# A change to a kernel

A Trainium2 kernel in raw Bass. Each change is traced through the code before it is run; then its result is given, and at the end why.

## The inputs

From the reference program:

~~~python
D_MODEL = 1024
BATCH = 1
SEQ = 256
DEPTH = 2
DEC_BATCH = 8
DEC_SEQ = 8
PAST_LEN = 2048
PAGE_SIZE = 128
HEAD_DIM = 64
ROT_DIM = HEAD_DIM // 4
ROPE_THETA = 500000.0
DIL_PAIRS = ((128, 1), (512, 4), (2048, 16))
N_GROUPS_A = 3
HEADS_PER_GROUP_A = 4
A_OUT = HEADS_PER_GROUP_A * HEAD_DIM
N_HEADS_B = 8
N_KV_B = 2
GQA_B = N_HEADS_B // N_KV_B
WINDOW_B = 128
B_Q = N_HEADS_B * HEAD_DIM
B_KV = N_KV_B * HEAD_DIM
IN_COLS = N_GROUPS_A * 3 * A_OUT + B_Q + 2 * B_KV + 2 * D_MODEL
D_FF = ((8 * D_MODEL // 3 + 127) // 128) * 128
BLK = 128
NORM_EPS = 1e-6
NEG = -1e30
SCALE = HEAD_DIM ** -0.5
kernel_name = "hybrid_dilated_sinkgqa_macaron_decode_step"
_drawn_inputs = setup_inputs
def setup_inputs(seed: int = 0) -> dict:
    key = jax.random.key(seed)
    ks = iter(jax.random.split(key, 24))
    f32 = jnp.float32
    def nrm(shape, scale):
        return jax.random.normal(next(ks), shape, f32) * scale
    def gain(shape):
        return 1.0 + 0.05 * jax.random.normal(next(ks), shape, f32)
    inp = {}
    inp["x_prompt"] = nrm((BATCH, SEQ, D_MODEL), 1.0)
    inp["x_sample"] = nrm((DEC_BATCH, DEC_SEQ, D_MODEL), 1.0)
    inp["cache_a1"] = nrm((DEPTH, DEC_BATCH, min(DIL_PAIRS[0][0], PAST_LEN), 2, HEADS_PER_GROUP_A, HEAD_DIM), 1.0)
    inp["cache_a2"] = nrm((DEPTH, DEC_BATCH, min(DIL_PAIRS[1][0], PAST_LEN), 2, HEADS_PER_GROUP_A, HEAD_DIM), 1.0)
    inp["cache_a3"] = nrm((DEPTH, DEC_BATCH, min(DIL_PAIRS[2][0], PAST_LEN), 2, HEADS_PER_GROUP_A, HEAD_DIM), 1.0)
    inp["cache_b"] = nrm((DEPTH, DEC_BATCH, min(WINDOW_B, PAST_LEN), 2, N_KV_B, HEAD_DIM), 1.0)
    inp["norm_ffn1"] = gain((DEPTH, D_MODEL))
    inp["ffn1_gate"] = nrm((DEPTH, D_MODEL, D_FF), D_MODEL ** -0.5)
    inp["ffn1_up"] = nrm((DEPTH, D_MODEL, D_FF), D_MODEL ** -0.5)
    inp["ffn1_down"] = nrm((DEPTH, D_FF, D_MODEL), D_FF ** -0.5)
    inp["norm_mix"] = gain((DEPTH, D_MODEL))
    inp["w_in"] = nrm((DEPTH, D_MODEL, IN_COLS), D_MODEL ** -0.5)
    inp["sinks"] = nrm((DEPTH, N_HEADS_B), 0.5)
    inp["w_branch_a"] = nrm((DEPTH, A_OUT, D_MODEL), A_OUT ** -0.5)
    inp["w_branch_b"] = nrm((DEPTH, B_Q, D_MODEL), B_Q ** -0.5)
    inp["w_out"] = nrm((DEPTH, D_MODEL, D_MODEL), D_MODEL ** -0.5)
    inp["norm_ffn2"] = gain((DEPTH, D_MODEL))
    inp["ffn2_gate"] = nrm((DEPTH, D_MODEL, D_FF), D_MODEL ** -0.5)
    inp["ffn2_up"] = nrm((DEPTH, D_MODEL, D_FF), D_MODEL ** -0.5)
    inp["ffn2_down"] = nrm((DEPTH, D_FF, D_MODEL), D_FF ** -0.5)
    inp["norm_final"] = gain((D_MODEL,))
    return inp
def setup_inputs(seed=0):
    import zlib
    import numpy as np
    out = dict(_drawn_inputs(seed))
    spreads = {}
    factors = {'sinks': 8.0}
    for name, (base, spread) in spreads.items():
        noise = np.random.default_rng([zlib.crc32(name.encode()), seed]).standard_normal(out[name].shape)
        drawn = base * np.exp(spread * noise) if base else spread * noise
        out[name] = __import__('jax').numpy.asarray(drawn.astype(out[name].dtype))
    for name, factor in factors.items():
        out[name] = (out[name] * factor).astype(out[name].dtype)
    return out
~~~

## The kernel

This version passes the check below. Parts that the changes do not touch are left out, as marked.

~~~python
from contextlib import ExitStack
import numpy as np
import concourse.bass as bass
from concourse import mybir
F32 = mybir.dt.float32
F32R = mybir.dt.float32r
ALU = mybir.AluOpType
ACT = mybir.ActivationFunctionType
P = 128
DEPTH = 2
D = 1024
SEQ = 256
NB, NT = 8, 8
TOK = SEQ + NB * NT
HD = 64
KD = D // P
F = ((8 * D // 3 + 127) // 128) * 128
KF = F // P
DILS = ((128, 1), (512, 4), (2048, 16))
NG = len(DILS)
SCALE = HD ** -0.5
EPS = 1e-6
NEG = -1e30
HALF = 32
CT = 13
WIN = 128
UT = 8
RAW = 4
RING = 4
DN_TILES = (6, 5, 6, 5)
DN_K0 = (0, 6, 11, 17)
BR_TILES = 6
W_OUT_AHEAD = 6
N_IN = 40
U_GU = (0, 132)
U_DN = (44, 176)
U_IN, U_BR, U_WO = 76, 116, 124
NU = 208
LOADS = (("x", 0), ("a", 0), ("x", 1), ("a", 1), ("x", 2), ("b", 0), ("x", 3), ("b", 1), ("w", 2), ("w", 3))
XPARTS = 4
LOAD_AFTER = {("b", 0): 0, ("b", 1): 1, ("w", 2): 2}
YPARTS = ((0, 1), (1, 3), (3, 5), (5, 6))
YPOOL = (6, 7)
IDLE_GAP = 3
HALF_UNIT = UT // 2 * P
START_RUNS = ((0, (0, 1)), (0, (2, 3)), (1, (0, 1, 2, 3)), (0, (4, 5)), (0, (6, 7)), (1, (4, 5, 6, 7)))
WARM = 14
TILE_C = 80
R_GU, R_DN = (0, 68), (44, 112)
R_BR, R_WO = 52, 60
NR = 120
COLS = [("q", _g, _c) for _c in range(2) for _g in range(NG)]
# ... lines 53 to 57 left out
KV_UNITS = [u for u, c in enumerate(COLS) if c[0] in "kv"]
K_UNITS = [u for u in KV_UNITS if COLS[u][0] == "k"]
QK_UNITS = [u for u, c in enumerate(COLS) if c[0] in "qk"]
G_UNITS = [u for u, c in enumerate(COLS) if c[0] in ("ga", "gb")]
def qk_slot(kind, g, c):
    if g == 3:
        return 0 if kind == "k" else 1 + c
    return (5 if kind == "q" else 11) + 2 * g + c
def v_slot(g, c):
    return 6 if g == 3 else 2 * g + c
ITEMS = [("A", 0, 0), ("A", 0, 1), ("A", 1, 0), ("A", 1, 1), ("SA", 0, 0), ("SA", 1, 0)]
ITEMS += [("B", _c, _t) for _c in range(2) for _t in range(2)] + [("SB", 0, 0)]
NI = len(ITEMS)
SA0 = ITEMS.index(("SA", 0, 0))
SINKED = [i for i, _i in enumerate(ITEMS) if _i[0] in ("B", "SB")]
KV_RING = 5
KST = 3
T1 = 3
QK_GATES, QK_GATE0 = 12, 5
ROWS_LATER = 3
N_KV = 4 * CT
K_FULL = (0, CT, CT + 1)
N_QM = CT + 2
BLOCKS = (((0, 0), (0, 1), (1, 0), (2, 0)), ((1, 1), (2, 1), (0, 0), (0, 1)))
NBK = 4
def tokens(parity):
    return slice(parity, SEQ, 2)
BEATS = {10: "S0", 12: "T0 S1", 15: "T1 O0 S2", 18: "T2 O1 S3", 21: "T3 O2 S4", 24: "T4 O3 S5",
         26: "T5 O4 S6", 28: "T6 O5 S7", 30: "T7 O6 S8", 32: "T8 O7 S9", 34: "T9 O8 S10", 36: "T10 O9", 38: "O10"}
TILES = {10: 4, 12: 4, 15: 5, 18: 5, 21: 4, 23: 4, 26: 4, 28: 4, 30: 5, 32: 4, 34: 4, 36: 5}
FILL_Q = 6
# ... lines 89 to 127 left out
INNER_ROWS = {}
STEPS = mixer_steps()
OUT_ORDER = [n for _k, n in STEPS if _k == "W"]
S_EVENTS = [n for _k, n in STEPS if _k == "S" and ITEMS[n][0] != "SA"]
T_EVENTS = [n for _k, n in STEPS if _k == "T"]
assert len(OUT_ORDER) == NI and len([_k for _k, _n in STEPS if _k in "KV"]) == N_KV
def before(kind, step):
    return sum(k == kind for k, _ in STEPS[:STEPS.index(step)])
def cache_load_places():
    at, last = {}, 0
    for kind, n in STEPS:
        if kind == "U":
            last = n
        if kind in ("K", "V"):
            at[n] = last
    return [8 + n for n in range(KV_RING)] + [min(at[n - KV_RING] + 7, 55) for n in range(KV_RING, N_KV)]
KV_PLACE = cache_load_places()
C_COS, C_SIN = 0, TOK
C_MA = 2 * TOK
C_MB = C_MA + NG * SEQ
C_SA = C_MB + SEQ
N_SA = NG * (P + HALF)
C_SB = C_SA + N_SA
N_SB = P + HALF
C_ID = C_SB + N_SB
N_C = C_ID + P
def constants():
# ... lines 155 to 158 left out
    pos = np.concatenate([np.arange(SEQ), np.tile(2048 + np.arange(NT), NB)]).astype(np.float32)
# ... lines 160 to 172 left out
    b, t = (np.arange(P) // HALF)[:, None], (np.arange(P) % NT)[:, None]
    r = np.arange(P)[None, :]
    nb, s = (np.arange(HALF) // NT)[None, :], (np.arange(HALF) % NT)[None, :]
    for g, (win, dil) in enumerate(DILS):
        row = r if g == 0 else t % dil + dil * r
        ok = (row >= t) & (row <= win + t)
        c[:, C_SA + g * P:C_SA + (g + 1) * P] = np.where(ok, 0, NEG)
        ok = (nb == b) & (s <= t) & ((t - s) % dil == 0)
        o = C_SA + NG * P + g * HALF
        c[:, o:o + HALF] = np.where(ok, 0, NEG)
    c[:, C_SB:C_SB + P] = np.where(r > t, 0, NEG)
    c[:, C_SB + P:C_SB + N_SB] = np.where((nb == b) & (s <= t), 0, NEG)
    c[:, C_ID:C_ID + P] = np.eye(P, dtype=np.float32)
    return c
BK_KV = 2
BK_THIRD = 4
BK_ROWS = 6
BK_S = 3
BK_T = 5
BK_O = 7
BK_DN = 4
BK_WO = 5
BK_BR = ((3, 4), (0, 1))
def build(nc, a):
    ctx = ExitStack()
    with ctx:
        def sb(name, shape, dt=F32, where=ctx):
            return where.enter_context(nc.sbuf_tensor(name, shape, dt))
        def sem(name):
            return ctx.enter_context(nc.semaphore(name))
        const = sb("const", [P, N_C])
        ones = sb("ones", [P, P])
        eps = sb("eps", [P, 1])
        gains = sb("gains", [P, 3 * DEPTH + 1, KD])
        sinks = sb("sinks", [P, DEPTH, 10])
        x = sb("x", [P, KD, TOK])
        zs = sb("zs", [P, 2, TOK])
        xhi = sb("xhi", [P, KD, TOK], F32R)
        xlo = sb("xlo", [P, KD, TOK], F32R)
        sq = sb("sq", [P, 2, TOK])
        ssq = sb("ssq", [P, TOK])
        ones_r = sb("ones_r", [P, P], F32R)
        ssq_hi = sb("ssq_hi", [P, TOK], F32R)
        ssq_lo = sb("ssq_lo", [P, TOK], F32R)
        rms = sb("rms", [P, TOK])
        rinv = sb("rinv", [P, TOK])
        raw = sb("raw", [P, RAW, UT * P])
        whi = sb("whi", [P, RING, UT * P], F32R)
        wlo = sb("wlo", [P, RING, UT * P], F32R)
        with ExitStack() as ffn:
            act_hi = sb("act_hi", [P, KF, TOK], F32R, ffn)
# ... lines 224 to 229 left out
        gate_mem = sb("gate", [P, 2 * KD - QK_GATES, TOK])
        ohi = sb("ohi", [P, BR_TILES, TOK], F32R)
        olo = sb("olo", [P, BR_TILES, TOK], F32R)
        with ExitStack() as att:
            kvc = sb("kvc", [P, KV_RING, NB * P], F32, att)
# ... lines 235 to 256 left out
        with ExitStack() as out_mem:
            mhi = sb("mhi", [P, KD, TOK], F32R, out_mem)
            mlo = sb("mlo", [P, KD, TOK], F32R, out_mem)
            ma = sb("ma", [P, 2, TOK], F32, out_mem)
            mb = sb("mb", [P, 2, TOK], F32, out_mem)
        qm = qm_mem[:, 0:4 * N_QM * 6 * NT].rearrange("p (b j n) -> p b j n", b=4, j=N_QM)
        sh = sq[:, 0, :]
        sq0, xg = wide, wide
        pm = qm_mem[:, :].rearrange("p (f b i n) -> p f b i n", f=2, b=4, i=CT)
        ps = ctx.enter_context(nc.psum_tensor("ps", [P, 8, 512], F32))
# ... lines 267 to 281 left out
        unit_used = sem("unit_used")
        taken = sem("taken")
        silu_done = sem("silu_done")
        prod_done = sem("prod_done")
# ... lines 286 to 331 left out
        mab_done = sem("mab_done")
        mhi_done = sem("mhi_done")
        mlo_done = sem("mlo_done")
# ... lines 335 to 339 left out
        def at(v):
            return bass.ds(v, 1)
        def plain(eng):
            eng.sem_inc(passed, 1)
        def gate(k):
            return qk[:, QK_GATE0 + k, :] if k < QK_GATES else gate_mem[:, k - QK_GATES, :]
        def unit_out(n):
            return ps[:, BK_THIRD if n == 2 else n % 2, 0:TOK]
        def segments(i):
            kind, _, t = ITEMS[i]
            return {"B": (P * (t + 1), 4), "A": (NBK * P, 2), "SB": (N_SB, 4), "SA": (N_SA, 1)}[kind]
        def segment(i, s):
            w = segments(i)[0]
            return e[:, s * w:(s + 1) * w]
        def out_place(i, o):
            kind, c, t = ITEMS[i]
            if kind == "B":
                return (o[:, 2 + 2 * c:4 + 2 * c, t * P:(t + 1) * P],
                        ps[:, BK_O, 0:2 * P].rearrange("p (c n) -> p c n", c=2))
            if kind == "A":
                return o[:, c, tokens(t)], ps[:, BK_O, 0:P]
            return (o[:, 2:6, SEQ:TOK].rearrange("p c (b n) -> p b c n", b=NB),
                    ps[:, BK_O, 0:2 * P].rearrange("p (b c n) -> p b c n", b=NB, c=4))
        def out_halves(half, hh, o):
            r = slice(HD * hh, HD * (hh + 1))
            s0 = SEQ + HALF * half
            src = ps[r, BK_O, 0:2 * (P + 2 * NT)].rearrange("p (c n) -> p c n", c=2)[:, :, 0:P]
            src = src.rearrange("p c (b x) -> p c b x", b=4)[:, :, :, NT * hh:NT * (hh + 1)]
            return o[r, 0:2, s0:s0 + HALF].rearrange("p c (b n) -> p c b n", b=4), src
        def skips_first_rows(u):
            kind, g, _ = COLS[u]
            return kind == "k" and g in (0, 3)
        def new_rows(g, c):
            return vnew[HALF * g:HALF * (g + 1), :, c * P:(c + 1) * P] if g < NG else vnb[:, :, :]
        def new_place(first, count):
            return BK_T + 1, slice(first * P, (first + count) * P)
        def score_wait(eng, L, i):
            eng.wait_ge(s_scores, L * len(S_EVENTS) + S_EVENTS.index(i) + 1)
        def transposed(i):
            return T_EVENTS.index(i) + 1
        def wait_item_out(eng, L, i):
            eng.wait_ge(s_pv, L * NI + OUT_ORDER.index(i) + 1)
        def k_stores(s):
            return len(K_UNITS[s::KST])
        def kvc_wait(eng, L, n):
            s = n % KV_RING
            per_layer = (N_KV - s + KV_RING - 1) // KV_RING
            eng.wait_ge(kvc_in[s], (L * per_layer + n // KV_RING + 1) * 16)
        def strided(ap, offset, dims):
            return bass.AP(tensor=ap.tensor, offset=ap.offset + offset, ap=[list(ap.ap[0])] + [list(d) for d in dims])
        @block.sync
        def _(sp):
# ... lines 392 to 400 left out
            def load_at(L, base, i, step, s, src, tiles):
                sp.wait_ge(wlo_done, L * NU + i * step + base + s + 1)
                sp.dma_start(raw[:, (base + s) % RAW, 0:tiles * P], src).then_inc(raw_in[(base + s) % RAW], 16)
            def one(ap):
                return ap.rearrange("o p n -> (o p) n")
            def ffn_loads(L, f):
                wg, wu, wd = (a[f"ffn{f + 1}_{k}"] for k in ("gate", "up", "down"))
                def group(i, copy):
                    for s in range(4):
                        w = (wg, wu)[s % 2]
                        load_at(L, U_GU[f], i, 4, s, one(w[at(L * KF + 2 * i + s // 2), :, :]), UT)
                        if copy is not None:
                            rows = slice(s * P // 4, (s + 1) * P // 4)
                            sp.dma_start(one(big_o[at(L), at(copy), f, rows, :].rearrange("l b k n -> (l b) k n")),
                                         one(big[at(L), at(copy), f, rows, :].rearrange("l b k n -> (l b) k n")))\
                                .then_inc(copy_out, 16)
# ... lines 417 to 466 left out
            def mixer_loads(L):
                w_in, w_br, w_out = a["w_in"], a["w_branch"], a["w_out"]
                for v in range(N_IN + 2 * KD):
# ... lines 470 to 475 left out
                    if v == 8:
                        sp.wait_ge(unit_used, L * NU + RING + U_IN)
                        sp.dma_start(vb[:, :, :], vpre_b(L)).then_inc(vb_in, 16)
                        sp.dma_start(kb[:, :], one(a["kcache_b"][at(L), :, :])).then_inc(kb_in, 16)
# ... lines 480 to 504 left out
            def vpre_b(L):
                return a["vcache_b"][at(L), :, :, :].rearrange("l p b f -> (l p) b f")
# ... lines 507 to 535 left out
        def _(pe):
            def product(out, slot, tile, hi, lo, first, last):
                w0, w1 = (w[:, slot, tile * P:(tile + 1) * P] for w in (whi, wlo))
                pe.matmul(out, w0, hi, start=first, stop=False)
                pe.matmul(out, w0, lo, start=False, stop=False)
                return pe.matmul(out, w1, hi, start=False, stop=last)
            def sum_squares(n):
                pe.wait_ge(ssqlo_done, n)
                pe.matmul(ps[:, BK_O, 0:TOK], ones_r[:, :], ssq_hi[:, :], start=True, stop=False)
                pe.matmul(ps[:, BK_O, 0:TOK], ones_r[:, :], ssq_lo[:, :], start=False, stop=True).then_inc(ms_ready, 1)
# ... lines 546 to 574 left out
            def ffn_products(L, f):
                def gate_up(i, units):
                    for s in units:
                        pe.wait_ge(wlo_done, L * NU + i * 4 + U_GU[f] + s + RAW + 1)
                        pe.wait_ge(taken, L * NR + i * 4 + R_GU[f] + s + 1)
                        for k in range(KD):
                            mm = product(ps[:, s, 0:TOK], s, k, xhi[:, k, :], xlo[:, k, :], k == 0, k == KD - 1)
                        mm.then_inc(unit_used, 1)
                def unit_by_halves(s):
                    for k in range(KD):
                        if k == 0:
                            pe.wait_ge(half_lo, s + 1)
                        elif k == KD // 2:
                            pe.wait_ge(wlo_done, RAW + s + 1)
                        mm = product(ps[:, s, 0:TOK], s, k, xhi[:, k, :], xlo[:, k, :], k == 0, k == KD - 1)
                    mm.then_inc(unit_used, 1)
                def first_gate_up(s):
                    pe.wait_ge(taken, L * NR + R_GU[f] + s + 1)
                    return ps[:, s, 0:TOK]
                def down(i, first):
                    for o in range(2):
                        pe.wait_ge(taken, L * NR + i * 2 + R_DN[f] + o + RING - 1)
                        for s in range(4):
                            pe.wait_ge(wlo_done, L * NU + i * 8 + U_DN[f] + 4 * o + s + RAW + 1)
                            for n in range(DN_TILES[s]):
                                k = DN_K0[s] + n
                                if first and o == 0:
                                    pe.wait_ge(actlo_done, L * 2 * KF + f * KF + 2 + k + 1)
                                mm = product(ps[:, BK_DN + o, 0:TOK], s, n, act_hi[:, k, :], act_lo[:, k, :],
                                             k == 0, k == KF - 1)
                            mm.then_inc(unit_used, 1)
# ... lines 606 to 619 left out
            def mixer_products(L):
# ... lines 621 to 745 left out
                    def q(b, j, c):
                        return qm[:, b, j, 2 * NT * c:2 * NT * c + HALF]
# ... lines 748 to 771 left out
                def cached_values(n):
                    half, i = divmod(n - 2 * CT, CT)
                    kvc_wait(pe, L, n)
                    if half == 1 and i == 0:
                        pe.wait_ge(osb_done, L * 2 + 1)
                    for b in range(4):
                        mm = pe.matmul(ps[HALF * b:HALF * (b + 1), BK_KV, 2 * P * half:2 * P * (half + 1)],
                                       pm[:, half, b, i, :],
                                       kvc[:, n % KV_RING, 2 * P * b:2 * P * (b + 1)],
                                       start=False, stop=i == CT - 1, skip_group_check=True)
                    mm.then_inc(kvc_used, 1)
                def output_rows(i):
                    pe.wait_ge(osb_done, L * 2 + ITEMS[i][1] + 1)
                    pe.wait_ge(s_olo, L * NI + OUT_ORDER.index(i))
                    for c in range(2):
                        mm = pe.transpose(ps[:, BK_O, c * P:(c + 1) * P], osb[:, c * P:(c + 1) * P], ident)
                    mm.then_inc(s_pv, 1)
# ... lines 789 to 810 left out
                for kind, n in STEPS:
                    if kind == "U" and n == 0:
                        first_units(L, U_IN, L * 3 + 1, lambda s: ps[:, s, 0:TOK])
                    elif kind == "U" and n > 1:
                        pe.wait_ge(wlo_done, L * NU + U_IN + n + RAW + 1)
                        if n > 2:
                            pe.wait_ge(zs_done, L * N_IN + n - 1)
                        for k in range(KD):
                            mm = product(unit_out(n), n % RING, k, xhi[:, k, :], xlo[:, k, :], k == 0, k == KD - 1)
                            if k == KD // 2 - 1 and n in INNER_ROWS:
                                token_rows(INNER_ROWS[n])
                        mm.then_inc(unit_used, 1)
                    elif kind == "S" and ITEMS[n][0] != "SA":
                        scores(n)
                    elif kind == "T":
                        transposes(n)
                    elif kind == "O":
                        values(n)
                    elif kind == "K":
                        cached_keys(n)
                    elif kind == "V":
                        cached_values(n)
                    elif kind == "X":
                        output_rows(n)
                for m in range(KD):
                    ba, bb = BK_BR[m % 2]
                    pe.wait_ge(wlo_done, L * NU + U_BR + m + RAW + 1)
                    if m == 0:
                        pe.wait_ge(s_olo, L * NI + NI)
                        pe.wait_ge(s_masked, L * NI + NI)
                    else:
                        if m == 1:
                            pe.wait_ge(zs_done, L * N_IN + N_IN)
                        pe.wait_ge(taken, L * NR + R_BR + m + RING - 1)
                    for k in range(BR_TILES):
                        out = ps[:, ba if k < 2 else bb, 0:TOK]
                        mm = product(out, m % RING, k, ohi[:, k, :], olo[:, k, :], k in (0, 2), k in (1, 5))
                    mm.then_inc(unit_used, 1)
                def w_out(m, ks):
                    for k in ks:
                        mm = product(ps[:, BK_WO + m % 2, 0:TOK], m % RING, k, mhi[:, k, :], mlo[:, k, :],
                                     k == 0, k == KD - 1)
                    return mm
                for m in range(KD):
                    if m != 1:
                        pe.wait_ge(wlo_done, L * NU + U_WO + m + RAW + 1)
                    if m >= 2:
                        pe.wait_ge(taken, L * NR + R_WO + m + RING - 1)
                        w_out(m, range(KD)).then_inc(unit_used, 1)
                    if m == 0:
                        for o in range(2):
                            pe.wait_ge(wlo_done, L * NU + U_WO + o + RAW + 1)
                            for k in range(W_OUT_AHEAD):
                                pe.wait_ge(mlo_done, L * KD + k + 1)
                                w_out(o, (k,))
                        for k in range(W_OUT_AHEAD, KD):
                            pe.wait_ge(mlo_done, L * KD + k + 1)
                            for o in range(2):
                                mm = w_out(o, (k,))
                                if k == KD - 1:
                                    mm.then_inc(unit_used, 1)
            pe.wait_ge(set_up, 3)
            for _ in range(WARM):
                pe.matmul(ps[:, BK_O, 0:P], ones[:, :], ones[:, :], start=True, stop=True)
            for L in range(DEPTH):
                ffn_products(L, 0)
                mixer_products(L)
                ffn_products(L, 1)
            def idle(n):
                for _ in range(n):
                    pe.matmul(ps[:, BK_ROWS, 0:TOK], whi[:, 0, 0:P], whi[:, 1, 0:TOK], start=True, stop=True)
# ... lines 882 to 900 left out
        def _(act):
            def round_unit(L, base, i, step, s, tiles):
                act.wait_ge(unit_used, L * NU + i * step + base + s + 1)
                act.wait_ge(raw_in[(base + s) % RAW], (L * (NU // RAW) + i * (step // RAW) + (base + s) // RAW + 1) * 16)
                nc.scalar.activation(whi[:, (base + s) % RING, 0:tiles * P], raw[:, (base + s) % RAW, 0:tiles * P],
                                     ACT.Copy).then_inc(whi_done, 1)
            def root(n):
                if n:
                    act.wait_ge(ssq_done, (n + 1) * (KD + 1))
                    nc.scalar.activation(ssq_hi[:, :], ssq[:, :], ACT.Copy).then_inc(ssqhi_done, 1)
                act.wait_ge(ms_ready, n + 1)
                nc.scalar.activation(rms[:, :], ps[:, BK_O, 0:TOK], ACT.Sqrt, bias=eps[:, :], scale=1.0 / D)\
                    .then_inc(rms_done, 1)
            def chunk(t, m):
                return t[:, m, :] if isinstance(m, int) else t[:, at(m), :].rearrange("p o n -> p (o n)")
            def gain(norm, m):
                if isinstance(norm, int) and isinstance(m, int):
                    return gains[:, norm, m:m + 1]
                g = gains[:, :, :].rearrange("p n k -> p (n k)")
                return g[:, at(norm * KD + m)]
            def round_x(norm, m, slot):
                nc.scalar.activation(chunk(xhi, m), chunk(x, m), ACT.Copy, scale=gain(norm, m)).then_inc(xhi_done, 1)
                act.wait_ge(ssq_done, norm * (KD + 1) + m)
                plain(act)
                nc.scalar.activation(sq[:, slot, :], chunk(x, m), ACT.Square).then_inc(sq_done, 1)
            def last_x(m, slot):
                norm = 3 * DEPTH
                act.wait_ge(ssq_done, norm * (KD + 1) + m)
                plain(act)
                nc.scalar.activation(sq[:, slot, :], chunk(x, m), ACT.Square).then_inc(sq_done, 1)
                nc.scalar.activation(chunk(xg, m), chunk(x, m), ACT.Copy, scale=gain(norm, m)).then_inc(xhi_done, 1)
            def ffn_act(L, f):
                def gate_up(i, first, tiles):
# ... lines 934 to 938 left out
                    for s in range(4):
                        if s % 2 == 0:
                            act.wait_ge(taken, L * NR + i * 4 + R_GU[f] + s + RING + 1)
                            nc.scalar.activation(gate_s[:, s // 2, :], gate_s[:, s // 2, :], ACT.Silu)\
                                .then_inc(silu_done, 1)
# ... lines 944 to 951 left out
                def down(i, tail):
                    for o in range(2):
# ... lines 954 to 957 left out
                        if o == 1 and tail == "end":
                            nc.scalar.activation(rms[:, 0:1], eps[:, :], ACT.Sqrt)
                        act.wait_ge(taken, L * NR + i * 2 + R_DN[f] + o + RING + 1)
                        if L == DEPTH - 1 and f == 1:
                            last_x(i * 2 + o, o)
# ... lines 963 to 971 left out
            def mixer_act(L):
                act.wait_ge(const_in, 32)
                for kind, n in STEPS:
                    if kind == "U":
                        if n == 0:
                            root(L * 3 + 1)
                        act.wait_ge(unit_used, L * NU + U_IN + n + RING + 1)
                        if n >= 2:
                            act.wait_ge(t1_done, L * N_IN + n - 1)
# ... lines 981 to 1070 left out
                for m in range(KD):
                    round_unit(L, U_BR + 4, 0, 0, m, BR_TILES if m < 4 else UT)
                    act.wait_ge(mab_done, L * KD + m + 1)
                    nc.scalar.activation(mhi[:, m, :], ma[:, m % 2, :], ACT.Copy).then_inc(mhi_done, 1)
                for m in range(KD):
                    round_unit(L, U_WO + 4, 0, 0, m, UT)
                    act.wait_ge(taken, L * NR + R_WO + m + RING + 1)
                    round_x(L * 3 + 2, m, m % 2)
            def start_half(s, b):
                cols = slice(b * HALF_UNIT, (b + 1) * HALF_UNIT)
                act.wait_ge(half_in[s] if s < 2 and b == 0 else raw_in[s], 16)
                nc.scalar.activation(whi[:, s, cols], raw[:, s, cols], ACT.Copy).then_inc(whi_done if b else half_hi, 1)
# ... lines 1083 to 1091 left out
            def square_half(h):
                m = slice(h * KD // 2, (h + 1) * KD // 2)
                nc.scalar.activation(sq0[:, m, :], x[:, m, :], ACT.Square).then_inc(sq_done, KD // 2)
# ... lines 1095 to 1118 left out
        def _(dve):
            def rest_unit(L, base, i, step, s, tiles):
                dve.wait_ge(whi_done, L * NU + i * step + base + s + 1)
                nc.vector.tensor_tensor(wlo[:, (base + s) % RING, 0:tiles * P], raw[:, (base + s) % RAW, 0:tiles * P],
                                        whi[:, (base + s) % RING, 0:tiles * P].bitcast(F32), ALU.subtract)\
                    .then_inc(wlo_done, 1)
            def chunk(t, m):
                return t[:, m, :] if isinstance(m, int) else t[:, at(m), :].rearrange("p o n -> p (o n)")
            def gain(norm, m):
                if isinstance(norm, int) and isinstance(m, int):
                    return gains[:, norm, m:m + 1]
                g = gains[:, :, :].rearrange("p n k -> p (n k)")
                return g[:, at(norm * KD + m)]
            def rest_x(norm, m):
                dve.wait_ge(xhi_done, norm * KD + m + 1)
                nc.vector.scalar_tensor_tensor(chunk(xlo, m), chunk(x, m), gain(norm, m), chunk(xhi, m).bitcast(F32),
                                               ALU.mult, ALU.subtract).then_inc(xs_ready, 1)
            def invert(n):
                if n:
                    dve.wait_ge(ssqhi_done, n)
                    nc.vector.tensor_tensor(ssq_lo[:, :], ssq[:, :], ssq_hi[:, :].bitcast(F32), ALU.subtract)\
                        .then_inc(ssqlo_done, 1)
                dve.wait_ge(rms_done, n + 1)
                nc.vector.reciprocal(rinv[:, :], rms[:, :]).then_inc(rinv_ready, 1)
                dve.wait_ge(rinv_ready, n + 1)
            def add_to_x(L, bank, m, result, factor):
                nc.vector.scalar_tensor_tensor(chunk(x, m), ps[:, bank, 0:TOK], factor, chunk(x, m),
                                               ALU.mult, ALU.add).then_inc(taken, 1)
                dve.wait_ge(taken, L * NR + result + RING + 1)
            def ffn_vec(L, f):
                def gate_up(i, first, tiles):
# ... lines 1150 to 1154 left out
                    for s in range(4):
                        dve.wait_ge(unit_used, L * NU + i * 4 + U_GU[f] + s + RING + 1)
                        if s % 2 == 0:
                            dve.wait_ge(actlo_done, L * 2 * KF + i * 2 + f * KF + s // 2 + 1)
                        nc.vector.tensor_tensor((gate_s, up_s)[s % 2][:, s // 2, :], ps[:, s, 0:TOK], rinv[:, :],
                                                ALU.mult).then_inc(taken, 1)
                        if not (early and s == 0):
                            rest_unit(L, U_GU[f] + 4, i, 4, s, tiles[s])
                def down(i, tail):
                    norm = L * 3 + 1 + 2 * f
                    for o in range(2):
                        for s in range(4):
                            if s == 3:
                                dve.wait_ge(unit_used, L * NU + i * 8 + U_DN[f] + 4 * o + s + RING + 1)
                                add_to_x(L, BK_DN + o, i * 2 + o, i * 2 + R_DN[f] + o, 0.5)
                            if not (o == 1 and tail == "end"):
                                rest_unit(L, U_DN[f] + 4, i, 8, 4 * o + s,
                                          UT if o == 1 and tail == "next" else DN_TILES[s])
                        if norm < 3 * DEPTH:
                            rest_x(norm, i * 2 + o)
# ... lines 1175 to 1181 left out
            def mixer_vec(L):
                dve.wait_ge(const_in, 32)
                def finish_gate(k):
                    dve.wait_ge(gtanh_done, L * 16 + k + 1)
                    nc.vector.tensor_scalar(gate(k), gate(k), 0.5, 0.5, ALU.mult, ALU.add)\
                        .then_inc(gate_ready, 1)
                shuffle = [p + 8 if p < 8 else p - 8 if p < 16 else p for p in range(32)]
                for kind, n in STEPS:
# ... lines 1190 to 1217 left out
                    elif kind == "w":
                        rest_unit(L, U_IN + 4, 0, 0, n, UT if n + 4 < N_IN else BR_TILES)
                    elif kind == "Q":
                        dve.wait_ge(qm_zero, L + 1)
                        if n == 0:
# ... lines 1223 to 1242 left out
                        mm.then_inc(qm_done, 1)
                    elif kind == "G":
                        finish_gate(G_UNITS.index(n))
                    elif kind == "S":
                        i = n
                        what, c, t = ITEMS[i]
                        w, segs = segments(i)
                        if what != "SA":
                            score_wait(dve, L, i)
                        elif c == 0:
                            dve.wait_ge(sts_done, L + 1)
                        else:
# ... lines 1255 to 1258 left out
                        for j in range(segs):
                            if what == "B":
                                to, src = segment(i, j), ps[:, BK_S + j // 2, j % 2 * w:(j % 2 + 1) * w]
                                mask = const[:, C_MB + SEQ - w:C_MB + SEQ]
                            elif what == "A":
                                to, src = segment(i, j), ps[:, BK_S + j, 0:w]
                                mask = const[:, C_MA + 2 * P * t:C_MA + 2 * P * t + w]
                            elif what == "SB":
                                to, src = segment(i, j), ps[:, BK_S + j // 2, j % 2 * w:(j % 2 + 1) * w]
                                mask = const[:, C_SB:C_SB + w]
# ... lines 1269 to 1272 left out
                            mm = nc.vector.tensor_tensor_reduce(out=to, in0=src, in1=mask, scale=1.0, scalar=-3e38,
                                                                op0=ALU.add, op1=ALU.max, accum_out=top)
                        mm.then_inc(s_max, 1)
                        dve.wait_ge(s_max, L * NI + i + 1)
                        if i in SINKED:
# ... lines 1278 to 1282 left out
                            nc.vector.scalar_tensor_tensor(nsk[:, :].rearrange("p (j c) -> p j c", j=2),
                                                           mx[:, :].rearrange("p (j c) -> p j c", j=2), -SCALE, sink,
                                                           ALU.mult, ALU.add)
                        nc.vector.tensor_scalar(nmx[:, 0:segs], mx[:, 0:segs], -SCALE, None, ALU.mult)\
                            .then_inc(s_masked, 1)
                    elif kind == "N":
                        segs = segments(n)[1]
                        dve.wait_ge(s_exp, L * NI + n + 1)
                        if n in SINKED:
                            nc.vector.tensor_tensor(den[:, :], den[:, :], esk[:, :], ALU.add).then_inc(s_den, 1)
                            dve.wait_ge(s_den, L * len(SINKED) + SINKED.index(n) + 1)
                        nc.vector.reciprocal(rden[:, 0:segs], den[:, 0:segs]).then_inc(s_rden, 1)
                        dve.wait_ge(s_rden, L * NI + n + 1)
                        for j in range(segs):
                            mm = nc.vector.tensor_scalar(segment(n, j), segment(n, j), rden[:, j:j + 1], None, ALU.mult)
                        mm.then_inc(s_norm, 1)
                    elif kind == "L":
                        dve.wait_ge(s_ohi, L * NI + OUT_ORDER.index(n) + 1)
                        pairs = []
                        if ITEMS[n][0] == "SA":
                            pairs = [(out_halves(ITEMS[n][1], hh, olo), out_halves(ITEMS[n][1], hh, ohi)[0])
                                     for hh in range(2)]
                        else:
                            pairs = [(out_place(n, olo), out_place(n, ohi)[0])]
                        for (to, src), hi in pairs:
                            mm = nc.vector.tensor_tensor(to, src, hi.bitcast(F32), ALU.subtract)
                        mm.then_inc(s_olo, 1)
                for m in range(KD):
                    ba, bb = BK_BR[m % 2]
                    dve.wait_ge(unit_used, L * NU + U_BR + m + RING + 1)
                    dve.wait_ge(gate_ready, L * 16 + 2 * m + 2)
                    if m >= 2:
                        dve.wait_ge(mlo_done, L * KD + m - 1)
                    nc.vector.tensor_tensor(ma[:, m % 2, :], ps[:, ba, 0:TOK], gate(2 * m), ALU.mult)
                    nc.vector.tensor_tensor(mb[:, m % 2, :], ps[:, bb, 0:TOK], gate(2 * m + 1), ALU.mult)\
                        .then_inc(taken, 1)
                    rest_unit(L, U_BR + 4, 0, 0, m, BR_TILES if m < 4 else UT)
                for m in range(KD):
                    dve.wait_ge(unit_used, L * NU + U_WO + m + RING + 1)
                    add_to_x(L, BK_WO + m % 2, m, R_WO + m, 1.0)
                    rest_unit(L, U_WO + 4, 0, 0, m, UT)
                    rest_x(L * 3 + 2, m)
            dve.sem_inc(wlo_done, RAW)
            dve.sem_inc(unit_used, RING)
            dve.sem_inc(taken, RING)
            dve.sem_inc(actlo_done, 2)
            nc.vector.memset(ones[:, :], 1.0).then_inc(set_up, 1)
            nc.vector.memset(eps[:, :], EPS).then_inc(set_up, 1)
            nc.vector.memset(ones_r[:, :].bitcast(F32), 1.0).then_inc(set_up, 1)
            def start_rest(s, b):
                cols = slice(b * HALF_UNIT, (b + 1) * HALF_UNIT)
                dve.wait_ge(whi_done if b else half_hi, s + 1)
                nc.vector.tensor_tensor(wlo[:, s, cols], raw[:, s, cols], whi[:, s, cols].bitcast(F32), ALU.subtract)\
                    .then_inc(wlo_done if b else half_lo, 1)
            dve.wait_ge(gains_in, 16)
            for part in range(XPARTS):
                dve.wait_ge(x_in[part], 16)
                for m in (2 * part, 2 * part + 1):
                    rest_x(0, m)
                start_rest(part % 2, part // 2)
            for step, (to, other) in enumerate((((0, 2), (2, 4)), ((4, 6), (6, 8)), ((0, 2), (4, 6)), ((0, 1), (1, 2)))):
# ... lines 1344 to 1348 left out
                else:
                    dve.wait_ge(tree_done, step)
                nc.vector.tensor_tensor(sq0[:, slice(*to), :], sq0[:, slice(*to), :], sq0[:, slice(*other), :], ALU.add)\
                    .then_inc(tree_done, 1)
            dve.sem_inc(ssq_done, KD + 1)
# ... lines 1354 to 1368 left out
        def _(pool):
            def chunk(t, m):
                return t[:, m, :] if isinstance(m, int) else t[:, at(m), :].rearrange("p o n -> p (o n)")
            def clear_squares(norm):
                pool.wait_ge(rinv_ready, norm)
                plain(pool)
                nc.gpsimd.memset(ssq[:, :], 0.0).then_inc(ssq_done, 1)
            def add_squares(norm, m, slot):
                pool.wait_ge(ssq_done, norm * (KD + 1) + m + 1)
                pool.wait_ge(sq_done, norm * KD + m + 1)
                nc.gpsimd.tensor_tensor(ssq[:, :], ssq[:, :], sq[:, slot, :], ALU.add).then_inc(ssq_done, 1)
            def ffn_pool(L, f):
                with pool.Fori(0, KF // 2) as i:
                    for q in range(2):
                        pool.wait_ge(silu_done, L * 2 * KF + i * 2 + f * KF + q + 1)
                        pool.wait_ge(taken, L * NR + i * 4 + R_GU[f] + 2 * q + 2 + RING)
                        nc.gpsimd.tensor_tensor(up_s[:, q, :], gate_s[:, q, :], up_s[:, q, :], ALU.mult)\
                            .then_inc(prod_done, 1)
                        pool.wait_ge(acthi_done, L * 2 * KF + i * 2 + f * KF + q + 1)
                        j = i * 2 + q
                        nc.gpsimd.tensor_tensor(chunk(act_lo, j), up_s[:, q, :], chunk(act_hi, j).bitcast(F32),
                                                ALU.subtract).then_inc(actlo_done, 1)
                norm = L * 3 + 1 + 2 * f
                clear_squares(norm)
# ... lines 1393 to 1396 left out
            def mixer_pool(L):
                pool.wait_ge(unit_used, L * NU + RING + U_IN)
                plain(pool)
                nc.gpsimd.memset(qm[:, :, :, :], 0.0).then_inc(qm_zero, 1)
                pool.wait_ge(tabs_ready, L * 2 + 2)
                for kind, n in STEPS:
                    if kind == "K" and n == 2 * CT - 1:
                        pool.wait_ge(kvc_used, L * N_KV + 2 * CT)
                        plain(pool)
                        nc.gpsimd.memset(qm_mem[:, :], 0.0).then_inc(pm_zero, 1)
                    if kind != "U":
                        continue
                    what, g, c = COLS[n]
                    pool.wait_ge(zs_done, L * N_IN + n + 1)
                    if n >= T1:
                        used_by = n - T1
                        if used_by in QK_UNITS:
                            pool.wait_ge(rope_done, L * 17 + QK_UNITS.index(used_by) + 1)
                        elif used_by in KV_UNITS:
                            pool.wait_ge(kvt_done, L * 14 + KV_UNITS.index(used_by) + 1)
                        else:
                            pool.wait_ge(gtanh_done, L * 16 + G_UNITS.index(used_by) + 1)
                    by = cosr if what in "qk" else rinv
                    nc.gpsimd.tensor_tensor(t1[:, n % T1, :], zs[:, n % 2, :], by[:, :], ALU.mult).then_inc(t1_done, 1)
                norm = L * 3 + 2
                for m in range(KD):
                    pool.wait_ge(taken, L * NR + R_BR + m + RING + 1)
                    nc.gpsimd.tensor_tensor(ma[:, m % 2, :], ma[:, m % 2, :], mb[:, m % 2, :], ALU.add)\
                        .then_inc(mab_done, 1)
                    pool.wait_ge(mhi_done, L * KD + m + 1)
                    nc.gpsimd.tensor_tensor(mlo[:, m, :], ma[:, m % 2, :], mhi[:, m, :].bitcast(F32), ALU.subtract)\
                        .then_inc(mlo_done, 1)
                clear_squares(norm)
                for m in range(KD):
                    add_squares(norm, m, m % 2)
            for L in range(DEPTH):
                ffn_pool(L, 0)
                mixer_pool(L)
                ffn_pool(L, 1)
            pool.wait_ge(spread_copied, 1)
            pool.wait_ge(xhi_done, (3 * DEPTH + 1) * KD)
            for m in YPOOL:
                nc.gpsimd.tensor_tensor(x[:, m, :], xg[:, m, :], rinv[:, :], ALU.mult).then_inc(ypool_done, 1)
def tiles_of(w, order=None):
    l, k, n = w.shape
    w = w.reshape(l, k // P, P, n // P, P).transpose(0, 3, 2, 1, 4).reshape(l, n // P, P, k)
    return np.ascontiguousarray(w if order is None else w[:, order]).reshape(-1, P, k)
def gqa_columns(w, axis):
    shape = list(w.shape)
    split = shape[:axis] + [2, 4, HD] + shape[axis + 1:]
    return w.reshape(split).swapaxes(axis, axis + 1).reshape(shape)
def lay_out(inputs):
# ... lines 1449 to 1454 left out
    rows = np.tile(np.repeat(s.reshape(DEPTH, 2, 4), NT, axis=2), 4)
# ... lines 1456 to 1485 left out
_OUTS = {"y": (P, KD, TOK)}
# ... lines 1487 to 1489 left out
def kernel(**inputs):
# ... lines 1491 to 1494 left out
    aps = {n: nc.dram_tensor(f"in_{n}", v.shape, mybir.dt.from_np(v.dtype), kind="ExternalInput").ap() for n, v in arrays.items()}
    for n, shape in _OUTS.items():
        aps[n] = nc.dram_tensor(f"out_{n}", shape, F32, kind="ExternalOutput").ap()
# ... lines 1498 to 1503 left out
~~~

## The check

Each version is built for the chip and then run in the instruction-level simulator with its race detector on. The run must end, and the outputs must be finite and agree with the reference within bounds. A version can fail by a data race, a semaphore race, a deadlock, NaN or inf, wrong values, a read of memory that it has not written, or a refusal by the build. The simulator fills memory that was never written with NaN and refuses most reads of bytes that still belong to an earlier tile.

## Change 1, to the kernel above

~~~diff
--- before.py
+++ after.py
@@ -191,8 +191,10 @@
 BK_T = 5
 BK_O = 7
 BK_DN = 4
-BK_WO = 5
-BK_BR = ((3, 4), (0, 1))
+BK_WO = (5, 6, 3)
+BK_BR = ((3, 4), (0, 1), (2, 7))
+LATE_LOW = 6
+DVE_CHUNK = KD - 1
 def build(nc, a):
     ctx = ExitStack()
     with ctx:
@@ -833,7 +835,7 @@
                     elif kind == "X":
                         output_rows(n)
                 for m in range(KD):
-                    ba, bb = BK_BR[m % 2]
+                    ba, bb = BK_BR[m % 3]
                     pe.wait_ge(wlo_done, L * NU + U_BR + m + RAW + 1)
                     if m == 0:
                         pe.wait_ge(s_olo, L * NI + NI)
@@ -841,21 +843,23 @@
                     else:
                         if m == 1:
                             pe.wait_ge(zs_done, L * N_IN + N_IN)
-                        pe.wait_ge(taken, L * NR + R_BR + m + RING - 1)
+                        if m > 2:
+                            pe.wait_ge(taken, L * NR + R_BR + m + RING - 2)
                     for k in range(BR_TILES):
                         out = ps[:, ba if k < 2 else bb, 0:TOK]
                         mm = product(out, m % RING, k, ohi[:, k, :], olo[:, k, :], k in (0, 2), k in (1, 5))
                     mm.then_inc(unit_used, 1)
                 def w_out(m, ks):
                     for k in ks:
-                        mm = product(ps[:, BK_WO + m % 2, 0:TOK], m % RING, k, mhi[:, k, :], mlo[:, k, :],
+                        mm = product(ps[:, BK_WO[m % 3], 0:TOK], m % RING, k, mhi[:, k, :], mlo[:, k, :],
                                      k == 0, k == KD - 1)
                     return mm
                 for m in range(KD):
                     if m != 1:
                         pe.wait_ge(wlo_done, L * NU + U_WO + m + RAW + 1)
                     if m >= 2:
-                        pe.wait_ge(taken, L * NR + R_WO + m + RING - 1)
+                        if m > 2:
+                            pe.wait_ge(taken, L * NR + R_WO + m + RING - 2)
                         w_out(m, range(KD)).then_inc(unit_used, 1)
                     if m == 0:
                         for o in range(2):
@@ -1308,7 +1312,7 @@
                             mm = nc.vector.tensor_tensor(to, src, hi.bitcast(F32), ALU.subtract)
                         mm.then_inc(s_olo, 1)
                 for m in range(KD):
-                    ba, bb = BK_BR[m % 2]
+                    ba, bb = BK_BR[m % 3]
                     dve.wait_ge(unit_used, L * NU + U_BR + m + RING + 1)
                     dve.wait_ge(gate_ready, L * 16 + 2 * m + 2)
                     if m >= 2:
@@ -1316,10 +1320,19 @@
                     nc.vector.tensor_tensor(ma[:, m % 2, :], ps[:, ba, 0:TOK], gate(2 * m), ALU.mult)
                     nc.vector.tensor_tensor(mb[:, m % 2, :], ps[:, bb, 0:TOK], gate(2 * m + 1), ALU.mult)\
                         .then_inc(taken, 1)
-                    rest_unit(L, U_BR + 4, 0, 0, m, BR_TILES if m < 4 else UT)
+                    if m == DVE_CHUNK:
+                        nc.vector.tensor_tensor(ma[:, m % 2, :], ma[:, m % 2, :], mb[:, m % 2, :], ALU.add)\
+                            .then_inc(mab_done, 1)
+                        rest_unit(L, U_BR + 4, 0, 0, m - 1, UT)
+                        dve.wait_ge(mhi_done, L * KD + m + 1)
+                        nc.vector.tensor_tensor(mlo[:, m, :], ma[:, m % 2, :], mhi[:, m, :].bitcast(F32),
+                                                ALU.subtract).then_inc(mlo_done, 1)
+                        rest_unit(L, U_BR + 4, 0, 0, m, UT)
+                    elif m < LATE_LOW:
+                        rest_unit(L, U_BR + 4, 0, 0, m, BR_TILES if m < 4 else UT)
                 for m in range(KD):
                     dve.wait_ge(unit_used, L * NU + U_WO + m + RING + 1)
-                    add_to_x(L, BK_WO + m % 2, m, R_WO + m, 1.0)
+                    add_to_x(L, BK_WO[m % 3], m, R_WO + m, 1.0)
                     rest_unit(L, U_WO + 4, 0, 0, m, UT)
                     rest_x(L * 3 + 2, m)
             dve.sem_inc(wlo_done, RAW)
@@ -1419,7 +1432,7 @@
                     by = cosr if what in "qk" else rinv
                     nc.gpsimd.tensor_tensor(t1[:, n % T1, :], zs[:, n % 2, :], by[:, :], ALU.mult).then_inc(t1_done, 1)
                 norm = L * 3 + 2
-                for m in range(KD):
+                for m in range(DVE_CHUNK):
                     pool.wait_ge(taken, L * NR + R_BR + m + RING + 1)
                     nc.gpsimd.tensor_tensor(ma[:, m % 2, :], ma[:, m % 2, :], mb[:, m % 2, :], ALU.add)\
                         .then_inc(mab_done, 1)
~~~

### Trace

1. The hunks in order.
 - Constants: `BK_WO` becomes banks 5, 6, 3. `BK_BR` gains pair (2, 7). `LATE_LOW` is 6 and `DVE_CHUNK` is 7.
 - PE branch loop: banks by `m % 3`; the `taken` wait applies only for m > 2 and its target drops by one.
 - PE `w_out`: banks by `m % 3`; the same relaxation.
 - DVE branch loop: banks by `m % 3`; at m = 7 it also does the `ma`+`mb` sum (`mab_done`) and the `mlo` remainder (`mlo_done`); `rest_unit` for m = 6 moves into m = 7.
 - DVE `add_to_x`: bank `BK_WO[m % 3]`.
 - Pool: the sum and remainder run for m = 0..6 only.

2. Branch bank reuse. `taken` begins 4 ahead (`dve.sem_inc(taken, RING)`). In layer 0, m = 3 waits for 52+3+2 = 57, so 53 real increments, the 53rd being branch m = 0. Its pair (3, 4) is then read. At m = 5 the target 59 means 55, the read of m = 2. At m = 7 the target 61 means 57, the read of m = 4, pair (0, 1). Each pair is free when rewritten.

3. First use without a `taken` wait. m = 1 writes banks 0 and 1, behind `zs_done` at N_IN, so the projection readers are finished. m = 2 writes 2 and 7. Bank 7 is `BK_O`, and m = 0 waited `s_olo` at L*NI+NI, after every item's output was read. Bank 2 is `BK_KV`; `output_rows` waits `osb_done` for both halves before it transposes, so its values were read out by then. Other readers of bank 2 are in left-out lines.

4. `w_out` banks. Could m = 2 overwrite bank 3 before branch m = 6 was read? PE has waited `mlo_done` up to L*KD+8 for k = 7. All eight contributions are then in, including Pool's for m = 6, which followed `taken` for m = 6. Bank 3 is free. m = 3 waits 60+3+2 = 65, 61 real, the read of m = 0 in bank 5. m = 7 waits 69, 65 real, the read of m = 4 in bank 6. Both match the ring of three.

5. Into the next FFN: its gate/up unit s = 3 writes bank 3, last used by `w_out` m = 5. It waits 68+3+1 = 72, 68 real increments, all eight `w_out` reads. Closed.

6. Moved `rest_unit`. For m = 0..5 the units are U_BR+4..U_BR+9. At m = 7, units U_BR+10 and U_BR+11 follow, in order, so `wlo_done` still counts eight. Does PE starve? Branch unit 7 needs the wlo written at m = 3, present. `w_out` 0 and 1 need those of m = 4 and 5, present. ACT reaches `mhi` for m = 7 after rounding U_BR+11, which needs raw slot 3 and unit 7 used. That load waits on the wlo of U_BR+7, finished at m = 3. There is no cycle.

7. DVE at m = 7, slot 1. The sequence is:
 - `nc.vector.tensor_tensor(ma[:, m % 2, :], ps[:, ba, 0:TOK], gate(2 * m), ALU.mult)`, with no increment;
 - the product into `mb[:, m % 2, :]`, `.then_inc(taken, 1)`;
 - `nc.vector.tensor_tensor(ma[:, m % 2, :], ma[:, m % 2, :], mb[:, m % 2, :], ALU.add)`.
 Does anything make the sum wait for the two products? No `wait_ge` stands between them. The sum reads the 320 columns of `mb` that the instruction directly in front writes. The Trainium skill's VectorE page says that the DRAIN does not make a same-engine read after write safe, and that the tail of a just-written tile was measured stale. Its remedies include a semaphore or an intervening DVE op. For `ma`, `mb`'s product intervenes, but for `mb` nothing does. The kernel elsewhere waits on itself at such places: `add_to_x` waits `taken`, the sum into `den` is followed by a wait on `s_den`, and `rinv` by one on `rinv_ready`. Earlier, Pool's sum was ordered by `pool.wait_ge(taken, ...)`; that wait was removed with m = 7 and nothing replaces it. This is an unordered read after write on every schedule.

8. Operands of the new DVE instructions: all F32 or F32R in SBUF with 320 columns, `mhi` through `bitcast(F32)`; `mlo` remains F32R. Legal. The overwrite of `ma` slot 1 at m = 7 waits `mlo_done` for six, so Pool's m = 5 reads are finished.

9. `mab_done` now has two producers. Pool adds the 7th increment in layer 0, DVE the 8th. ACT for m = 6 waits for 7. Does DVE's come after Pool's? DVE at m = 7 has waited only `mlo_done` ≥ 6 (Pool's m = 5), `unit_used` and `gate_ready`. Unit 7 on PE needs `taken` only through m = 4. None of these includes Pool's sum for m = 6. DVE's increment can therefore meet ACT's wait for 7 while `ma` slot 0 lacks its sum. That is a semaphore race.

10. `mlo_done` has the same shape. DVE's remainder for m = 7 waits `mhi_done` ≥ 8, Pool's for m = 6 waits ≥ 7, and nothing orders the two increments. PE's wait for 7 before k = 6 can be met by either.

11. Ranking. The unsynchronised sum of step 7 is met as the added DVE instruction reads `mb`, in layer 0, whatever the timing. The increment of `mab_done` comes only at completion of that same instruction, so the ambiguity of step 9 and then step 10 come later. PSUM ring, slots and progress hold on the printed lines. The forecast is a data race on `mb` (and `ma`) in the VectorE sum at m = 7, with the semaphore race as the nearest alternative.

Verdict before the run: it fails with a data race (chance of passing: 4 in 100).

### Result

The version failed with a data race.

~~~text
RaceCondition: Single-core race (core 0)
READ(ma) without proper synchronization with prior op WRITE(ma) which is DVE instruction #468, but this READ is only synchronized with DVE instructions through #464.
Prior Instruction I-11305 : DVE TensorTensor wait:S[mlo_done]>=6 out=[dt.float32@ma_set+320:[[640, 128], [1, 320]]] in=[dt.float32@ps_set:[[4096, 128], [1, 320]], dt.float32@gate_set+640:[[1280, 128], [1, 320]]] op=AluOpType.mult 
Current Instruction I-11307 : DVE TensorTensor out=[dt.float32@ma_set+320:[[640, 128], [1, 320]]] in=[dt.float32@ma_set+320:[[640, 128], [1, 320]], dt.float32@mb_set+320:[[640, 128], [1, 320]]] op=AluOpType.add  update:S[mab_done]++1
~~~

## Trying a fix

Step 7 found it: I-11307, the `mab_done` sum, reads `ma` slot 1, written by I-11305, DVE #468, while synchronised only through #464. `mlo_done` >= 6 dates it to layer 0, m = 7. A wait on `taken` covers both products; steps 9 and 10 need waits too.

~~~diff
--- before.py
+++ after.py
@@ -1322,8 +1322,11 @@
                         .then_inc(taken, 1)
                     if m == DVE_CHUNK:
+                        dve.wait_ge(taken, L * NR + R_BR + m + RING + 1)
+                        dve.wait_ge(mab_done, L * KD + m)
                         nc.vector.tensor_tensor(ma[:, m % 2, :], ma[:, m % 2, :], mb[:, m % 2, :], ALU.add)\
                             .then_inc(mab_done, 1)
                         rest_unit(L, U_BR + 4, 0, 0, m - 1, UT)
                         dve.wait_ge(mhi_done, L * KD + m + 1)
+                        dve.wait_ge(mlo_done, L * KD + m)
                         nc.vector.tensor_tensor(mlo[:, m, :], ma[:, m % 2, :], mhi[:, m, :].bitcast(F32),
                                                 ALU.subtract).then_inc(mlo_done, 1)
~~~

`taken` at 64 in layer 0 means 60 real increments, the last from the `mb` product, so both products precede the sum. Waiting for seven on `mab_done` and `mlo_done` puts each VectorE increment behind Pool's seven. Pool's m = 6 work needs only `taken` from m = 6 and ACT's seventh `mhi`, so no cycle forms. The remaining risk is an unprinted reader of bank 2 or of memory that `mlo` shares. Chance of passing: 84 in 100.

The patched version passed the check.

The pass confirms, in the simulator only (the patched version was not run on a chip), that the three waits together are enough and end without deadlock. The patch cures the fault and keeps the change. It gives up some overlap: VectorE's last sum follows Pool's sum for m = 6, and its remainder follows Pool's. No run tested the `mab_done` and `mlo_done` waits alone.

## Why change 1 failed

A read needs synchronisation with an earlier write of the same bytes even on its own engine; the message reports a read that lacked it. Before the change, `pool.wait_ge(taken, ...)` ordered Pool's sum behind both products.

Whether a chip would read `mb` stale is not shown (not run): the Trainium skill's VectorE page measured stale values on trn2 in a copy of only the tail of a tile just written, while this sum reads all 320 columns from the first. In the reported `ma` pair the product into `mb` intervenes; the page measured that one intervening op removed the staleness, so the checker is stricter than that measurement.

The trace in hindsight. The forecast was right, and step 7 decided it. Step 7 put the weight on `mb`, while the message names `ma`; the forecast in step 11 covered both.

Steps 9 and 10 named a second fault, which the run stopped before showing. An increment that a wait did not count is safe when ordered after the wait or after the increments that it counted; VectorE's were ordered after neither. The patched version orders them after Pool's seven. Its pass supports the bank and unit counts of steps 2 to 6 in the simulator. Step 3 rested partly on left-out readers of bank 2.

To carry over. When work moves from another engine onto the engine that produces its inputs, check that the wait which ordered it moves too, and that semaphores which now have two producers keep their increments in the order the waits assume.
